# A change to a kernel

A Trainium2 kernel in raw Bass. Each change is traced through the code before it is run; then its result is given, and at the end why.

## The inputs

From the reference program:

~~~python
D_MODEL = 1024
BATCH = 1
SEQ = 512
DEPTH = 1
CHUNK = 64
PLE_DIM = 256
SB_HEADS = 8
SB_HEAD_DIM = 64
SB_WIDTH = SB_HEADS * SB_HEAD_DIM
SGU_GROUPS = 8
SGU_WIDTH = 512
SGU_GROUP_DIM = SGU_WIDTH // SGU_GROUPS
SGU_BLOCK = 128
QBLK = 128
N_EXPERTS = 32
TOP_K = 4
D_EXPERT = 1024
SWIGLU_ALPHA = 1.702
SWIGLU_LIMIT = 7.0
MOE_BLOCK = 128
EPS = 1e-6
SPLITS = (SB_WIDTH, SB_WIDTH, SB_WIDTH, SGU_WIDTH, SGU_WIDTH, D_MODEL, D_MODEL)
IN_COLS = sum(SPLITS)
kernel_name = 'hybrid_stickbreak_sgu_moe_block'
_drawn_inputs = setup_inputs
def setup_inputs(seed: int = 0) -> dict:
    key = jax.random.key(seed)
    ks = jax.random.split(key, 24)
    f32 = jnp.float32
    nrm = lambda k, shape, s: jax.random.normal(k, shape, f32) * s
    gain = lambda k, shape: 1.0 + 0.02 * jax.random.normal(k, shape, f32)
    return {
        'x': jax.random.normal(ks[0], (BATCH, SEQ, D_MODEL), f32),
        'p': jax.random.normal(ks[1], (DEPTH, BATCH, SEQ, PLE_DIM), f32),
        'g_mix': gain(ks[2], (DEPTH, D_MODEL)),
        'w_in': nrm(ks[3], (DEPTH, D_MODEL, IN_COLS), D_MODEL ** -0.5),
        'w_out_a': nrm(ks[4], (DEPTH, SB_WIDTH, D_MODEL), SB_WIDTH ** -0.5),
        'w_out_b': nrm(ks[5], (DEPTH, SGU_WIDTH, D_MODEL), SGU_WIDTH ** -0.5),
        'w_out': nrm(ks[6], (DEPTH, D_MODEL, D_MODEL), D_MODEL ** -0.5),
        'sgu_norm': gain(ks[7], (DEPTH, SGU_WIDTH)),
        'sgu_w': nrm(ks[8], (DEPTH, SGU_GROUPS, SGU_BLOCK, SGU_BLOCK), SGU_BLOCK ** -0.5),
        'sgu_b': 1.0 + 0.02 * jax.random.normal(ks[9], (DEPTH, SGU_GROUPS, SGU_BLOCK), f32),
        'g_moe': gain(ks[10], (DEPTH, D_MODEL)),
        'w_router': nrm(ks[11], (DEPTH, D_MODEL, N_EXPERTS), D_MODEL ** -0.5),
        'b_router': nrm(ks[12], (DEPTH, N_EXPERTS), 0.01),
        'w1': nrm(ks[13], (DEPTH, N_EXPERTS, D_MODEL, 2 * D_EXPERT), D_MODEL ** -0.5),
        'b1': nrm(ks[14], (DEPTH, N_EXPERTS, 2 * D_EXPERT), 0.02),
        'w2': nrm(ks[15], (DEPTH, N_EXPERTS, D_EXPERT, D_MODEL), D_EXPERT ** -0.5),
        'b2': nrm(ks[16], (DEPTH, N_EXPERTS, D_MODEL), 0.02),
        'g_ple': gain(ks[17], (DEPTH, D_MODEL)),
        'w_ple_gate': nrm(ks[18], (DEPTH, D_MODEL, D_MODEL), D_MODEL ** -0.5),
        'w_ple_proj': nrm(ks[19], (DEPTH, PLE_DIM, D_MODEL), PLE_DIM ** -0.5),
        'g_final': gain(ks[20], (D_MODEL,)),
    }
def setup_inputs(seed=0):
    import zlib
    import numpy as np
    out = dict(_drawn_inputs(seed))
    spreads = {}
    factors = {'b1': 6.145, 'b2': 7.048, 'g_ple': 45.33, 'g_final': 8.691}
    for name, (base, spread) in spreads.items():
        noise = np.random.default_rng([zlib.crc32(name.encode()), seed]).standard_normal(out[name].shape)
        drawn = base * np.exp(spread * noise) if base else spread * noise
        out[name] = jnp.asarray(drawn.astype(out[name].dtype))
    for name, factor in factors.items():
        out[name] = (out[name] * factor).astype(out[name].dtype)
    return out
~~~

## The kernel

This version passes the check below. Parts that the changes do not touch are left out, as marked.

~~~python
from contextlib import ExitStack
import concourse.bass as bass
from concourse import mybir
ALU = mybir.AluOpType
ACT = mybir.ActivationFunctionType
F32 = mybir.dt.float32
BF16 = mybir.dt.bfloat16
I32 = mybir.dt.int32
U32 = mybir.dt.uint32
AX_X = mybir.AxisListType.X
P = 128
EPS = 1e-6
SWIGLU_ALPHA = 1.702
SWIGLU_LIMIT = 7.0
TOP_K = 4
SLOTS = 64
SGU_CHUNK = 64
def hybrid_block(nc, x, p, g_mix, w_in, w_out_a, w_out_b, w_out, sgu_norm, sgu_w, sgu_b, g_moe, w_router,
                 b_router, w1, b1, w2, b2, g_ple, w_ple_gate, w_ple_proj, g_final, out, dbg=None):
    T, D = x.shape[1], x.shape[2]
    NT = T // P
    KD = D // P
    WIDTH = w_out_a.shape[1]
    KW = WIDTH // P
    HD = 64
    HP = WIDTH // (2 * HD)
    GROUPS = sgu_w.shape[1]
    E = w_router.shape[2]
    DE = w2.shape[2]
    PLE = p.shape[3]
    KP = PLE // P
    MAX_BLOCKS = (E * (SLOTS - 1) + T * TOP_K) // SLOTS
    NG = MAX_BLOCKS + 1
    ROWS = T + SLOTS
    CH = KD * WIDTH
    assert CH == 4096 and D == 1024 and DE == 1024 and NT == 4 and E == 32
    with ExitStack() as ctx:
        def sb(name, shape, dt=F32):
            return ctx.enter_context(nc.sbuf_tensor(name, shape, dt))
        def sem(name):
            return ctx.enter_context(nc.semaphore(name))
        c_rows = nc.dram_tensor("c_rows", (T, D), F32).ap()
        acc_rows = nc.dram_tensor("acc_rows", (ROWS, D), F32).ap()
        pp_rows = nc.dram_tensor("pp_rows", (T, D), F32).ap()
# ... lines 45 to 47 left out
        def chunk(i, lo=0, n=CH):
            return arena[:, i * CH + lo:i * CH + lo + n]
# ... lines 50 to 88 left out
        small = sb("small", [P, 64])
# ... lines 90 to 100 left out
        side_i = sb("side_i", [P, E + 1], I32)
        perm_i = sb("perm_i", [P, E + 1], I32)
        g_idx = sb("g_idx", [SLOTS, 1], I32)
        s_idx = sb("s_idx", [P, 1], I32)
# ... lines 105 to 107 left out
        ATT = (NT + 3 + 2 + 1) * P
# ... lines 109 to 127 left out
        heavy = sb("heavy", [P, 6, E])
        n_heavy = sb("n_heavy", [P, 8])
        zeros_e = sb("zeros_e", [P, E])
        posm = sb("posm", [P, NT, E])
        pos = sb("pos", [P, NT * TOP_K])
        pos_i = sb("pos_i", [P, 3, NT * TOP_K], I32)
        pos_f = lg[:, 0, 0:2 * NT * TOP_K].rearrange("p (a j) -> p a j", a=2)
        load_i = pos_i[:, :, :].rearrange("p a j -> p (a j)")[:, 0:E]
        tab_t = mask[:, :, :].rearrange("p (a t) e -> p a (t e)", a=2)
        ps = ctx.enter_context(nc.psum_tensor("ps", [P, 8, 512], F32))
        place_sums = ps[:, 1, 0:3 * E + 1]
        s = {n: sem(n) for n in (
            "g_mix_in", "small_in", "g_bc_in", "wm_in", "bias_in", "x_again", "const_dve", "const_pool", "ident_ok",
            "sq_done", "rms_ok", "sqrt_done", "xn_ok", "xT_tr", "aT_act", "aT_dve", "wm_tr", "wmT_ok",
            "unit_done", "evac_act", "evac_dve", "z_done", "tri_done",
            "abs_ok", "ln_ok", "exp_ok", "sp_ok", "sp_masked", "w_ok", "w_masked",
            "ln_stats", "ln_std", "vs_ok", "ob_ok", "ob_tmp", "merged_ok", "oa_ok",
            "h_ok", "h_sq", "h_var", "h_std", "c_ok", "c_tr", "cT_ok", "logit_done", "c_written", "acc_done",
            "top_ok", "gexp_ok", "mask_ok", "rank_done", "route_ok", "place_ok", "place_done", "table_done", "first_ok", "tables_ok",
            "dve_step", "act_step", "pool_step", "bias_ok",
            "tx_done", "xg_in", "xT_ok", "hA_done", "hB_done", "glu_ok", "sig_ok", "act_ok",
            "tA_done", "actT_ok", "mm2lo_done", "y_done", "y_ok", "y_free", "sel_ok", "moe_step", "tx_turn", "dma_turn", "load_turn",
            "p_in", "p_tr", "pT_ok", "pp_done", "pp_ok", "pp_written", "pp_in", "t_sq", "t_var", "t_std", "t_rec",
            "h_tr", "hT_act", "hT_dve",
            "pg_done", "pg_sig", "h2_ok", "f_sq", "f_var", "f_std", "out_ok", "out_written",
        )}
        w1_in = [sem(f"w1_in_{j}") for j in range(4)]
        w2lo_in = [sem(f"w2lo_in_{j}") for j in range(2)]
        w2hi_in = [sem(f"w2hi_in_{j}") for j in range(2)]
        x_in = [sem(f"x_in_{t}") for t in range(NT)]
        ring_in = {c: sem(f"ring_in_{c}") for c in (2, 3, 6, 7)}
        GROUP_BUF = {"q": 2, "k": 3, "v": 6, "vs": 7, "u": 2, "ga0": 3, "ga1": 6, "gb0": 7, "gb1": 2,
                     "woa": 3, "wob": 2, "wo0": 7, "wo1": 6}
        LOAD_ORDER = ["q", "k", "v", "vs", "u", "ga0", "ga1", "gb0", "gb1", "woa", "wo1", "wo0", "wob"]
        COLS = {"q": 0, "k": 1, "v": 2, "u": 3, "vs": 4, "ga0": 5, "ga1": 6, "gb0": 7, "gb1": 8}
        fill = [(g, j) for g in ("vs", "u", "ga0", "ga1", "gb0", "gb1") for j in range(4)]
        units = [(g, j) for g in ("q", "k", "v") for j in range(4)]
        pe_plan = [("unit", u) for u in units]
        PER = len(fill) // HP // 2
        for hp in range(HP):
# ... lines 168 to 176 left out
        pe_plan += [("unit", ("woa", j)) for j in range(KD)] + [("unit", ("wob", j)) for j in range(KD)]
        units = [a for k, a in pe_plan if k == "unit"]
        MIX_UNITS = len(units)
        units += [("wo", j) for j in range(2 * NT)]
        ON_ACT = ("q", "v", "vs", "u", "ga0", "ga1", "gb0", "gb1", "out")
        evac_of, counts = {}, {"evac_act": 0, "evac_dve": 0}
        for u in units:
            e = "evac_act" if u[0] in ON_ACT else "evac_dve"
            counts[e] += 1
            evac_of[u] = (e, counts[e])
        unit_no = {u: i + 1 for i, u in enumerate(units)}
        def unit_bank(u):
            return ps[:, 6 + (unit_no[u] - 1) % 2, :]
        last_unit = {g: (g, 3) for g in COLS} | {"woa": ("woa", KD - 1), "wob": ("wob", KD - 1)}
        ring_count = {}
        seen = {c: 0 for c in ring_in}
        prev_in_buf, last_of = {}, {}
        for g in LOAD_ORDER:
            c = GROUP_BUF[g]
            seen[c] += 1
            ring_count[g] = 16 * seen[c]
            prev_in_buf[g] = last_of.get(c)
            last_of[c] = g
        def tr_bank(t):
            return 6 * (t % 2)
        def logit_ps(t):
            return ps[:, 3 if t == NT - 1 else 2, t * E:(t + 1) * E]
        def ring_wait(eng, g):
            eng.wait_ge(ring_in[GROUP_BUF[g]], ring_count[g])
        OFF = {0: 0, 1: 512, 3: 896, 2: 1024}
        w_in_v = w_in[0].rearrange("(k p) n -> p k n", p=P)
        def ring_view(g, k=KD):
            return chunk(GROUP_BUF[g]).rearrange("p (k n) -> p k n", k=k)
        x_v = x[0].rearrange("(t p) d -> p t d", p=P)
        out_v = out[0].rearrange("(t p) d -> p t d", p=P)
        w1_v = w1[0].rearrange("e (k p) n -> p e k n", p=P)
        w2_v = w2[0].rearrange("e (k p) n -> p e k n", p=P)
        wproj = chunk(10, 0, 2048).rearrange("p (k n) -> p k n", k=KP)
        p_sb = chunk(10, 2048, 1024).rearrange("p (t c) -> p t c", t=NT)
        pT = chunk(10, 3072, 1024).rearrange("p (k t) -> p k t", k=KP)
        pp_out = chunk(7).rearrange("p (t n) -> p t n", t=NT)
        wg = w1_buf[:, 0, 0]
        pp = chunk(8).rearrange("p (t n) -> p t n", t=NT)
        gf_bc = chunk(2, 0, 1024)
        hf = chunk(4).rearrange("p (t c) -> p t c", t=NT)
        hT = [chunk(5, 1024 * t, 1024).rearrange("p (k t) -> p k t", k=KD) for t in range(NT)]
        outs_sb = chunk(6).rearrange("p (t c) -> p t c", t=NT)
        sg = [chunk(7, 1024 * i, 1024) for i in range(2)]
        wg_in = [sem(f"wg_in_{n}") for n in range(2)]
        acc_in = [sem(f"acc_in_{t}") for t in range(NT)]
        block = ctx.enter_context(nc.Block())
        @block.sync
        def _(sp):
            def load_group(g):
# ... lines 231 to 234 left out
                elif g in ("woa", "wob"):
                    w = w_out_a if g == "woa" else w_out_b
                    src = w[0].rearrange("(k p) n -> p k n", p=P)
                else:
                    n = int(g[2])
                    src = w_out[0].rearrange("(k p) n -> p k n", p=P)[:, 4 * n:4 * n + 4, :]
# ... lines 241 to 244 left out
            with nc.allow_non_contiguous_dma(reason="gains by feature on partitions: 20 kB once"):
                sp.dma_start(g_mix_c[:], g_mix[0].rearrange("(k p) -> p k", p=P)).then_inc(s["g_mix_in"], 16)
            load_group(LOAD_ORDER[0])
            with nc.allow_non_contiguous_dma(reason="gains by feature on partitions: 20 kB once"):
                sp.dma_start(sgu_g_c[:], sgu_norm[0].rearrange("(k p) -> p k", p=P)).then_inc(s["small_in"], 16)
                sp.dma_start(g_ple_c[:], g_ple[0].rearrange("(k p) -> p k", p=P)).then_inc(s["small_in"], 16)
            for j in range(GROUPS):
                sp.dma_start(sgu_b_bc[64 * (j % 2):64 * (j % 2) + 64, j // 2, :],
                             sgu_b[0, j:j + 1, :].to_broadcast([64, P])).then_inc(s["small_in"], 16)
            sp.dma_start(b_router_bc[:], b_router[0:1, :].to_broadcast([P, E])).then_inc(s["small_in"], 16)
            sp.dma_start(w_router_sb[:], w_router[0].rearrange("(k p) e -> p k e", p=P)).then_inc(s["small_in"], 16)
            sp.dma_start(wm_raw, sgu_w[0].rearrange("g t s -> t g s")).then_inc(s["wm_in"], 16)
            for g in LOAD_ORDER[1:4]:
                load_group(g)
            sp.dma_start(g_moe_bc[:], g_moe[0:1, :].to_broadcast([P, D])).then_inc(s["g_bc_in"], 16)
            for i in range(3):
                sp.dma_start(bias_f32[32 * i:32 * i + 32, 0:2 * DE], b1[0]).then_inc(s["bias_in"], 16)
                sp.dma_start(bias_f32[32 * i:32 * i + 32, 2 * DE:3 * DE], b2[0]).then_inc(s["bias_in"], 16)
            for g in LOAD_ORDER[4:-1]:
                load_group(g)
            sp.wait_ge(s["unit_done"], unit_no[("out", HP - 1)])
            for t in range(NT):
                sp.dma_start(xs[:, t, :], x_v[:, t, :]).then_inc(s["x_again"], 16)
            load_group(LOAD_ORDER[-1])
            sp.wait_ge(s["ob_ok"], GROUPS // 2)
            sp.dma_start(wproj, w_ple_proj[0].rearrange("(k p) n -> p k n", p=P)).then_inc(s["p_in"], 16)
            sp.dma_start(p_sb, p[0, 0].rearrange("(t p) d -> p t d", p=P)).then_inc(s["p_in"], 16)
            def arrival(j, n):
                if j < 8:
                    return w1_in[j % 4], 16 * (2 * n + j // 4 + 1)
                return (w2lo_in if j < 10 else w2hi_in)[j % 2], 16 * (n + 1)
            def load_piece(j, e, side):
                k = slice(2 * (j % 4), 2 * (j % 4) + 2)
                if j < 8:
                    dst = w1_buf[:, side, j // 4, k, :]
                    src = w1_v[:, e, k, DE * (j // 4):DE * (j // 4 + 1)]
                else:
                    h2 = slice(2 * (j % 2), 2 * (j % 2) + 2)
                    dst = w2lo_buf[:, side, h2, :] if j < 10 else w2hi_buf[:, h2, :]
                    src = w2_v[:, e, 2 * (j - 8):2 * (j - 8) + 2, :]
                sp.dma_start(dst, src).then_inc(arrival(j, 0)[0], 16)
            def load_first(js, e, ahead=3):
                for i, j in enumerate(js):
                    if i >= ahead:
                        sp.wait_ge(*arrival(js[i - ahead], e))
                    load_piece(j, e, e)
            sp.wait_ge(s["merged_ok"], KD)
            sp.wait_ge(s["unit_done"], unit_no[("wob", KD - 1)])
            load_first(range(10), 0)
            sp.wait_ge(s["unit_done"], len(units))
            load_first((0, 1, 4, 5), 1, 2)
            sp.wait_ge(s["acc_done"], 16 * (NT + 1))
            sp.wait_ge(s["c_ok"], NT)
            load_first((2, 3), 1)
            for t in range(NT):
                sp.wait_ge(s["pp_ok"], t + 1)
                sp.dma_start(pp_rows_v[:, t, :], pp_out[:, t, :]).then_inc(s["pp_written"], 16)
            sp.wait_ge(s["xg_in"], 16)
            sp.wait_ge(s["pp_written"], 16 * NT)
            sp.wait_ge(s["tables_ok"], 1)
            load_first(range(6, 10), 1)
            first_expert = sp.value_load(perm_i[0:1, 0:1], min_val=0, max_val=1)
            for j in (10, 11):
                load_piece(j, first_expert, None)
            with sp.Fori(2, E) as pos_:
                two_back = sp.value_load(cum_i[0:1, bass.ds(pos_ - 1, 1)], min_val=1, max_val=MAX_BLOCKS)
                last_expert = sp.value_load(perm_i[0:1, bass.ds(pos_ - 1, 1)], min_val=0, max_val=E - 1)
                expert = sp.value_load(perm_i[0:1, bass.ds(pos_, 1)], min_val=0, max_val=E - 1)
                side = sp.value_load(side_i[0:1, bass.ds(pos_, 1)], min_val=0, max_val=1)
                AT = 4
                order = [(j, pos_) for j in range(AT)] + [(j, pos_ - 1) for j in (10, 11)] + \
                    [(j, pos_) for j in range(AT, 10)]
                seq = [(j, p_ - 1) for j, p_ in order[-3:]] + order
                for i, (j, p_) in enumerate(order):
                    if j == 0:
                        sp.wait_ge(s["hA_done"], two_back)
# ... lines 321 to 324 left out
                    elif j == 10:
                        sp.wait_ge(s["y_done"], two_back)
                    sp.wait_ge(*arrival(*seq[i]))
                    sp.sem_inc(s["load_turn"], 1)
                    load_piece(j, expert if j < 10 else last_expert, side)
            last_expert = sp.value_load(perm_i[0:1, E - 1:E], min_val=0, max_val=E - 1)
            one_back = sp.value_load(cum_i[0:1, E - 1:E], min_val=1, max_val=MAX_BLOCKS)
            sp.wait_ge(s["y_done"], one_back)
            sp.sem_inc(s["load_turn"], 1)
            for j in (10, 11):
                load_piece(j, last_expert, None)
            nb = sp.value_load(cum_i[0:1, E:E + 1], min_val=1, max_val=MAX_BLOCKS)
            wg_v = w_ple_gate[0].rearrange("(k p) n -> p k n", p=P)
            sp.wait_ge(s["hA_done"], nb)
# ... lines 339 to 353 left out
        def _(pe):
            def wait_unit_bank(u):
                n = unit_no[u]
                if n > 2:
                    e, c = evac_of[units[n - 3]]
                    pe.wait_ge(s[e], c)
            pe.wait_ge(s["ident_ok"], 1)
            for t in range(NT):
                pe.wait_ge(s["xn_ok"], t + 1)
                for k in range(KD):
                    last = pe.transpose(ps[:, k, t * P:(t + 1) * P], xs[:, t, k * P:(k + 1) * P], ident[:, :])
            last.then_inc(s["xT_tr"], 1)
            pe.wait_ge(s["aT_act"], KD // 2)
            pe.wait_ge(s["aT_dve"], KD // 2)
            def product_T(u, w, j, rhs, nk):
                for k in range(nk):
                    last = pe.matmul(unit_bank(u), w[:, k, j * P:(j + 1) * P], rhs[:, k, :],
                                     start=(k == 0), stop=(k == nk - 1))
                return last
            def unit(u):
                g, j = u
                wait_unit_bank(u)
                if g in ("q", "k", "u", "ga0", "ga1", "gb0", "gb1"):
                    if j == 0:
                        ring_wait(pe, g)
                    last = product_T(u, ring_view(g), j, aT, KD)
                elif g in ("v", "vs"):
                    if j == 0:
                        ring_wait(pe, g)
                    w = ring_view(g)
                    for k in range(KD):
                        last = pe.matmul(unit_bank(u), aT[:, k, j * P:(j + 1) * P], w[:, k, :],
                                         start=(k == 0), stop=(k == KD - 1))
                elif g == "out":
                    pe.wait_ge(s["w_masked"], 2 * (j + 1))
                    for t in range(NT):
                        for i in range(2):
                            last = pe.matmul(unit_bank(u)[HD * i:HD * i + HD, t * P:],
                                             v[:, t, (2 * j + i) * HD:(2 * j + i + 1) * HD],
                                             att_e[i][:, OFF[t]:OFF[t] + (NT - t) * P],
                                             start=(t == 0), stop=(t == NT - 1), skip_group_check=True)
                elif g == "sv":
                    pe.wait_ge(s["vs_ok"], NT)
                    pe.wait_ge(s["wmT_ok"], 1)
                    for t in range(NT):
                        for i in range(2):
                            last = pe.matmul(unit_bank(u)[64 * i:64 * i + 64, t * P:(t + 1) * P],
                                             vs[:, t, (2 * j + i) * 64:(2 * j + i + 1) * 64],
                                             wmT[:, 2 * j + i, :], start=True, stop=True, skip_group_check=True)
                elif g == "woa":
                    if j == 0:
                        ring_wait(pe, g)
                        e, c = evac_of[("out", HP - 1)]
                        pe.wait_ge(s[e], c)
                    last = product_T(u, ring_view(g, KW), j, oaT, KW)
                elif g == "wob":
                    if j == 0:
                        ring_wait(pe, g)
                        pe.wait_ge(s["ob_ok"], GROUPS // 2)
                    last = product_T(u, ring_view(g, KW), j, obT, KW)
                else:
                    t, n = j // 2, j % 2
                    if j == 0:
                        ring_wait(pe, "wo0")
                        ring_wait(pe, "wo1")
                        pe.wait_ge(s["merged_ok"], KD)
                    for k in range(KD):
                        last = pe.matmul(unit_bank(u), merged[:, k, t * P:(t + 1) * P],
                                         ring_view(f"wo{k // 4}", 4)[:, k % 4, n * 512:(n + 1) * 512],
                                         start=(k == 0), stop=(k == KD - 1))
                last.then_inc(s["unit_done"], 1)
            for kind, a in pe_plan:
                if kind == "unit":
                    unit(a)
                    if a == ("q", 3):
                        pe.wait_ge(s["wm_in"], 16)
                        for g in range(GROUPS):
                            last = pe.transpose(ps[:, g // 4, (g % 4) * P:(g % 4 + 1) * P], wm_raw[:, g, :], ident[:, :])
# ... lines 432 to 466 left out
            def c_transposes(t):
                pe.wait_ge(s["c_ok"], t + 1)
                for k in range(KD):
                    last = pe.transpose(ps[:, k // 4, (k % 4) * P:(k % 4 + 1) * P], xs[:, t, k * P:(k + 1) * P],
                                        ident[:, :])
                last.then_inc(s["c_tr"], 1)
            def logits(t):
                pe.wait_ge(s["cT_ok"], t + 1)
                for k in range(KD):
                    last = pe.matmul(logit_ps(t), cT[:, k, :], w_router_sb[:, k, :],
                                     start=(k == 0), stop=(k == KD - 1))
                last.then_inc(s["logit_done"], 1)
# ... lines 479 to 500 left out
            for t in range(NT):
                for t2 in range(t + 1):
                    pe.matmul(ps[:, 2, t * E:(t + 1) * E], (upper_b if t2 == t else ones_b)[:, :], mask_b[:, t2, :],
                              start=(t2 == 0), stop=(t2 == t))
            for t in range(NT):
                last = pe.matmul(ps[:, 2, NT * E:(NT + 1) * E], ones_b[:, :], mask_b[:, t, :],
                                 start=(t == 0), stop=(t == NT - 1))
            last.then_inc(s["rank_done"], 1)
            def projection(t, n):
                if n == 0 and t > 1:
                    pe.wait_ge(s["pp_ok"], t - 1)
                for k in range(KP):
                    last = pe.matmul(ps[:, 4 + 2 * (t % 2) + n, :], pT[:, k, t * P:(t + 1) * P],
                                     wproj[:, k, n * 512:(n + 1) * 512], start=(k == 0), stop=(k == KP - 1))
                if n == 1:
                    last.then_inc(s["pp_done"], 1)
            def table(t):
                pe.wait_ge(s["route_ok"], t + 1)
                for j in range(TOP_K * t, TOP_K * t + TOP_K):
                    for half in range(2):
                        last = pe.matmul(ps[64 * half:64 * half + 64, 0, 0:2 * NG], route[:, j, 0:SLOTS],
                                         route[:, j, SLOTS:SLOTS + 2 * NG], start=(j == 0),
                                         stop=(j == NT * TOP_K - 1), skip_group_check=True)
                return last
            pe.wait_ge(s["pT_ok"], 1)
            projection(0, 0)
            projection(0, 1)
            projection(1, 0)
            pe.wait_ge(s["place_ok"], 1)
            pe.matmul(place_sums, neg1[0:E, :], place_terms[0:E, :], start=True, stop=True).then_inc(s["place_done"], 1)
            projection(1, 1)
            projection(2, 0)
            projection(2, 1)
            table(0)
            projection(3, 0)
            table(1)
            projection(3, 1)
            table(2)
            table(3).then_inc(s["table_done"], 1)
            def x_transposes():
                for k in range(KD):
                    last = pe.transpose(ps[:, 3, k * SLOTS:(k + 1) * SLOTS], xg[0:SLOTS, k * P:(k + 1) * P],
                                        ident[0:SLOTS, 0:SLOTS])
                last.then_inc(s["tx_done"], 1)
            def act_transposes(g, b):
                pe.wait_ge(s["act_ok"], 2 * g + b + 1)
                for c in range(2):
                    last = pe.transpose(ps[:, 4 + b, c * P:(c + 1) * P], glu[:, b, c * P:(c + 1) * P], ident[:, :])
                last.then_inc(s["tA_done"], 1)
            def experts_block(g, e, n_load, side):
                pe.wait_ge(s["sel_ok"], e + 1)
                pe.wait_ge(s["xT_ok"], g + 1)
                for b in range(2):
# ... lines 554 to 557 left out
                    for k in range(KD):
                        if b == 1 and k == 4:
                            act_transposes(g, 0)
                        if k % 2 == 0:
                            pe.wait_ge(w1_in[k // 2], 32 * n_load + 16 * (b + 1))
                        for half in range(2):
                            last = pe.matmul(ps[64 * half:64 * half + 64, b, :], xT[:, k, :],
                                             w1_buf[:, side, b, k, 512 * half:512 * half + 512],
                                             start=False, stop=(k == KD - 1), skip_group_check=True)
                    last.then_inc(s["hA_done" if b == 0 else "hB_done"], 1)
                pe.wait_ge(s["xg_in"], 16 * g + 32)
                pe.sem_inc(s["tx_turn"], 1)
                x_transposes()
                pe.wait_ge(s["y_ok"], g + 1)
                for half in range(2):
                    col = 2 * DE + 512 * half
                    pe.matmul(ps[64 * half:64 * half + 64, 2, :], sel_cur[:, side, :],
                              bias_sb[:, col:col + 512], start=True, stop=False, skip_group_check=True)
                for b in range(2):
                    pe.wait_ge(s["actT_ok"], 2 * g + b + 1)
                    w2 = (w2lo_buf[:, side], w2hi_buf)[b]
                    for k in range(4):
                        if b == 0 and k == 2:
                            act_transposes(g, 1)
                        if k % 2 == 0:
                            if b == 0:
                                pe.wait_ge(w2lo_in[k // 2], 16 * n_load + 16)
                            else:
                                pe.wait_ge(w2hi_in[k // 2], 16 * e + 16)
                        for half in range(2):
                            last = pe.matmul(ps[64 * half:64 * half + 64, 2, :],
                                             actT[:, b, k % 2, 64 * (k // 2):64 * (k // 2) + 64],
                                             w2[:, k, 512 * half:512 * half + 512],
                                             start=False, stop=(b == 1 and k == 3), skip_group_check=True)
                    last.then_inc(s["mm2lo_done" if b == 0 else "y_done"], 1)
            def expert(e, before_first):
                first = pe.value_load(cum_i[0:1, bass.ds(e, 1)], min_val=0, max_val=MAX_BLOCKS)
                end = pe.value_load(cum_i[0:1, bass.ds(e + 1, 1)], min_val=1, max_val=MAX_BLOCKS)
                n_load = pe.value_load(load_i[0:1, bass.ds(e, 1)], min_val=0, max_val=E - 1)
                side = pe.value_load(side_i[0:1, bass.ds(e, 1)], min_val=0, max_val=1)
                before_first()
                with pe.If(side == 0):
                    with pe.Fori(first, end) as g:
                        experts_block(g, e, n_load, 0)
                with pe.Else():
                    with pe.Fori(first, end) as g:
                        experts_block(g, e, n_load, 1)
            def first_transposes():
                pe.wait_ge(s["xg_in"], 16)
                x_transposes()
            pe.wait_ge(s["tables_ok"], 1)
            expert(0, first_transposes)
            with pe.Fori(1, E) as e:
                expert(e, lambda: None)
            def h_transposes(t):
                pe.wait_ge(acc_in[t], 16)
                if t > 1:
                    pe.wait_ge(s["hT_act"], t - 1)
                    pe.wait_ge(s["hT_dve"], t - 1)
                for k in range(KD):
                    last = pe.transpose(ps[:, tr_bank(t) + k // 4, (k % 4) * P:(k % 4 + 1) * P],
                                        hf[:, t, k * P:(k + 1) * P], ident[:, :])
                last.then_inc(s["h_tr"], 1)
            def gate(t):
                pe.wait_ge(s["hT_act"], t + 1)
                pe.wait_ge(s["hT_dve"], t + 1)
                for n in range(2):
                    if t == 0:
                        pe.wait_ge(wg_in[n], 16)
                    if t:
                        pe.wait_ge(s["pg_sig"], 2 * (t - 1) + n + 1)
                    for k in range(KD):
                        last = pe.matmul(ps[:, 2 + n, :], hT[t][:, k, :], wg[:, k, n * 512:(n + 1) * 512],
                                         start=(k == 0), stop=(k == KD - 1))
                    last.then_inc(s["pg_done"], 1)
            h_transposes(0)
            for t in range(NT):
                if t + 1 < NT:
                    h_transposes(t + 1)
                gate(t)
        @block.scalar
        def _(act):
            for t in range(NT):
                act.wait_ge(x_in[t], 16)
                act.activation(junk, xs[:, t, :], ACT.Square, accum_out=small[:, t:t + 1]).then_inc(s["sq_done"], 1)
                act.wait_ge(s["rms_ok"], t + 1)
                act.activation(small[:, 4 + t:5 + t], small[:, 4 + t:5 + t], ACT.Sqrt).then_inc(s["sqrt_done"], 1)
            act.wait_ge(s["g_mix_in"], 16)
            act.wait_ge(s["xT_tr"], 1)
            for k in range(0, KD, 2):
                act.activation(aT[:, k, :], ps[:, k, :], ACT.Copy, scale=g_mix_c[:, k:k + 1]).then_inc(s["aT_act"], 1)
            def evac(u):
                g, j = u
                act.wait_ge(s["unit_done"], unit_no[u])
                bank = unit_bank(u)
                if g == "q":
                    ins = act.activation(qT[:, j, :], bank, ACT.Copy, scale=float(HD) ** -0.5)
                elif g == "v":
                    ins = act.activation(v[:, j, :], bank, ACT.Copy)
                elif g == "out":
                    ins = act.activation(oaT[:, j, :], bank, ACT.Copy)
                elif g == "vs":
                    ins = act.activation(vs[:, j, :], bank, ACT.Gelu_apprx_tanh)
                elif g == "u":
                    ins = act.activation(uT[:, j, :], bank, ACT.Gelu_apprx_tanh)
                else:
                    if g == "gb0" and j == 0:
                        act.wait_ge(s["bias_ok"], 1)
                    dst = gateA if g[1] == "a" else gateB
                    ins = act.activation(dst[:, 4 * int(g[2]) + j, :], bank, ACT.Exp, scale=-1.0)
                ins.then_inc(s["evac_act"], 1)
            for kind, a in pe_plan:
# ... lines 670 to 688 left out
                elif kind == "ln":
                    act.wait_ge(s["ln_stats"], 1)
                    act.activation(small[:, 12:16], small[:, 8:12], ACT.Sqrt).then_inc(s["ln_std"], 1)
            def square_h(t):
                act.wait_ge(s["h_ok"], 2 * (t + 1))
                act.activation(ps[:, 4:6, :].rearrange("p b n -> p (b n)"), h[:, t, :], ACT.Square,
                               accum_out=small[:, 20 + t:21 + t]).then_inc(s["h_sq"], 1)
                act.wait_ge(s["h_var"], t + 1)
                act.activation(small[:, 28 + t:29 + t], small[:, 24 + t:25 + t], ACT.Sqrt).then_inc(s["h_std"], 1)
            def cT_copy(t):
                act.wait_ge(s["c_tr"], t + 1)
                act.activation(cT[:, :, :].rearrange("p k t -> p (k t)"), ps[:, 0:2, :].rearrange("p b n -> p (b n)"),
                               ACT.Copy).then_inc(s["cT_ok"], 1)
# ... lines 702 to 722 left out
            def x_copy():
                act.activation(xT[:, :, :].rearrange("p k s -> p (k s)"), ps[:, 3, :], ACT.Copy).then_inc(s["xT_ok"], 1)
            act.wait_ge(s["tx_done"], 1)
            x_copy()
            n_all = act.value_load(cum_i[0:1, E:E + 1], min_val=1, max_val=MAX_BLOCKS)
            with act.Fori(0, n_all) as g:
                for b in range(2):
# ... lines 730 to 737 left out
            def hT_copy(t):
                act.wait_ge(s["h_tr"], t + 1)
                for k in range(KD // 2):
                    last = act.activation(hT[t][:, k, :], ps[:, tr_bank(t), k * P:(k + 1) * P], ACT.Copy,
                                          scale=g_ple_c[:, k:k + 1])
                last.then_inc(s["hT_act"], 1)
            hT_copy(0)
            hT_copy(1)
            for t in range(NT):
# ... lines 747 to 749 left out
                act.activation(ps[:, 4:6, :].rearrange("p b n -> p (b n)"), hf[:, t, :], ACT.Square,
                               accum_out=small[:, 32 + t:33 + t]).then_inc(s["t_sq"], 1)
            act.wait_ge(s["t_var"], 1)
            act.activation(small[:, 40:40 + NT], small[:, 36:36 + NT], ACT.Sqrt).then_inc(s["t_std"], 1)
            act.wait_ge(s["t_rec"], 1)
            for t in range(NT):
                for n in range(2):
                    act.wait_ge(s["pg_done"], 2 * t + n + 1)
                    act.activation(sg[t % 2][:, 512 * n:512 * n + 512], ps[:, 2 + n, :], ACT.Sigmoid,
                                   scale=small[:, 32 + t:33 + t]).then_inc(s["pg_sig"], 1)
                    if n == 0 and t + 2 < NT:
                        hT_copy(t + 2)
                if t == NT - 1:
                    act.activation(small[:, 56:57], small[:, 36:37], ACT.Sqrt)
                for n in range(2):
                    act.wait_ge(s["h2_ok"], 2 * t + n + 1)
                    act.activation(ps[:, 4 + n, :], hf[:, t, 512 * n:512 * n + 512], ACT.Square,
                                   accum_out=small[:, 44 + 2 * n:45 + 2 * n]).then_inc(s["f_sq"], 1)
                act.wait_ge(s["f_var"], t + 1)
                act.activation(small[:, 52 + t:53 + t], small[:, 48 + t:49 + t], ACT.Sqrt).then_inc(s["f_std"], 1)
        @block.vector
        def _(dve):
            done = [0]
            def link(ins):
                done[0] += 1
                ins.then_inc(s["dve_step"], 1)
                dve.wait_ge(s["dve_step"], done[0])
            link(dve.memset(zeros_e[:], 0.0))
            for t in range(NT):
                dve.wait_ge(s["sq_done"], t + 1)
                dve.tensor_scalar(small[:, 4 + t:5 + t], small[:, t:t + 1], 1.0 / D, EPS, ALU.mult,
                                  ALU.add).then_inc(s["rms_ok"], 1)
                dve.wait_ge(s["sqrt_done"], t + 1)
                link(dve.reciprocal(small[:, 16 + t:17 + t], small[:, 4 + t:5 + t]))
                dve.tensor_scalar(xs[:, t, :], xs[:, t, :], small[:, 16 + t:17 + t], None,
                                  ALU.mult).then_inc(s["xn_ok"], 1)
            dve.wait_ge(s["g_mix_in"], 16)
            dve.wait_ge(s["xT_tr"], 1)
            for k in range(1, KD, 2):
                dve.tensor_scalar(aT[:, k, :], ps[:, k, :], g_mix_c[:, k:k + 1], None, ALU.mult).then_inc(s["aT_dve"], 1)
            dve.wait_ge(s["small_in"], 16 * (4 + GROUPS))
            dve.wait_ge(s["wm_tr"], 1)
            link(dve.tensor_copy(wmT[:, :, :].rearrange("p g t -> p (g t)"),
                                 ps[:, 0:2, :].rearrange("p b n -> p (b n)")))
            dve.memset(wmT[SGU_CHUNK:P, :, 0:SGU_CHUNK], 0.0).then_inc(s["wmT_ok"], 1)
            def evac(u):
                g, j = u
                dve.wait_ge(s["unit_done"], unit_no[u])
                bank = unit_bank(u)
                if g == "k":
                    dve.tensor_copy(kT[:, j, :], bank).then_inc(s["evac_dve"], 1)
                elif g == "sv":
                    b3 = bank.rearrange("p (t n) -> p t n", t=NT)
                    bias = sgu_b_bc[:, j:j + 1, :].to_broadcast([P, NT, P])
                    link(dve.scalar_tensor_tensor(out=b3, in0=b3, scalar=sgu_g_c[:, j:j + 1], in1=bias,
                                                  op0=ALU.mult, op1=ALU.add))
                    e, c = evac_of[("u", j)]
                    dve.wait_ge(s[e], c)
                    link(dve.tensor_tensor(obT[:, j, :], bank, uT[:, j, :], ALU.mult))
                    dve.sem_inc(s["ob_ok"], 1)
                    dve.sem_inc(s["evac_dve"], 1)
                elif g in ("woa", "wob"):
                    gt = gateA if g == "woa" else gateB
                    link(dve.tensor_tensor(gt[:, j, :], gt[:, j, :], bank, ALU.mult))
                    dve.sem_inc(s["evac_dve"], 1)
                    if g == "wob":
                        dve.tensor_tensor(merged[:, j, :], gateA[:, j, :], gateB[:, j, :],
                                          ALU.add).then_inc(s["merged_ok"], 1)
            def sigmoid(u):
                g, j = u
                e, c = evac_of[u]
                dve.wait_ge(s[e], c)
                gt = (gateA if g[1] == "a" else gateB)[:, 4 * int(g[2]) + j, :]
                link(dve.tensor_scalar(gt, gt, 1.0, None, ALU.add))
                link(dve.reciprocal(gt, gt))
            for kind, a in pe_plan:
# ... lines 826 to 829 left out
                elif kind == "unit" and a == ("vs", 3):
                    dve.wait_ge(s["evac_act"], evac_of[a][1])
                    for t in range(NT):
                        link(dve.bn_stats(bn6[:, t, :], vs[:, t, :]))
                        link(dve.bn_aggr(bn2[:, t, :], bn6[:, t, :]))
                    dve.tensor_scalar(small[:, 8:12], bn2[:, :, 1], EPS, None, ALU.add).then_inc(s["ln_stats"], 1)
                elif kind == "ln":
                    dve.wait_ge(s["ln_std"], 1)
                    link(dve.reciprocal(small[:, 56:60], small[:, 12:16]))
                    for t in range(NT):
                        dve.tensor_scalar(vs[:, t, :], vs[:, t, :], bn2[:, t, 0:1], small[:, 56 + t:57 + t],
                                          ALU.subtract, ALU.mult).then_inc(s["vs_ok"], 1)
                elif kind == "z":
                    zs = [ps[:, 3 * i:3 * i + 3, :].rearrange("p b n -> p (b n)")[:, 0:ATT] for i in range(2)]
                    for i in range(2):
                        dve.wait_ge(s["ln_ok"], 2 * a + i + 1)
                        dve.scalar_tensor_tensor(out=att_s[i], in0=zs[i], scalar=0.0, in1=att_e[i],
                                                 op0=ALU.max, op1=ALU.add).then_inc(s["sp_ok"], 1)
            dve.wait_ge(s["x_again"], 16 * NT)
            dve.wait_ge(s["g_bc_in"], 16)
            for t in range(NT):
                for n in range(2):
# ... lines 852 to 862 left out
                dve.scalar_tensor_tensor(out=xs[:, t, :], in0=h[:, t, :], scalar=small[:, 60 + t % 2:61 + t % 2],
                                         in1=g_moe_bc[:, :], op0=ALU.mult, op1=ALU.mult).then_inc(s["c_ok"], 1)
            dve.wait_ge(s["const_pool"], 1)
            link(dve.tensor_copy(iota_f[:, :], iota_i[:, :]))
            for ts in (range(NT - 1), range(NT - 1, NT)):
# ... lines 868 to 874 left out
                link(last)
                dve.tensor_scalar(nmax[:, sl], top_v[:, sl, 0], -1.0, None, ALU.mult).then_inc(s["top_ok"], 1)
                for t in ts:
                    last = dve.max_index(top_i[:, t, :], top_v[:, t, :], lg[:, t, :])
# ... lines 879 to 946 left out
            for t in range(NT):
# ... lines 948 to 954 left out
                link(dve.tensor_tensor(route[:, ks, SLOTS + NG:SLOTS + 2 * NG], hot,
                                       gates[:, t, :].unsqueeze(2).to_broadcast(shape), ALU.mult))
                dve.tensor_scalar(hot, hot, tok1_f[:, t:t + 1], None, ALU.mult).then_inc(s["route_ok"], 1)
            dve.tensor_scalar(cum_i[:, :], place_sums[:, E:2 * E + 1], -1.0, None, ALU.mult)
            link(dve.tensor_scalar(cum_f[:, 0:E], place_sums[:, 2 * E + 1:3 * E + 1], -1.0, -1.0, ALU.mult, ALU.add))
# ... lines 960 to 975 left out
            STEPS = 10
            def experts_block(g):
                for b in range(2):
                    hh = ps[:, b, :].rearrange("p (n two) -> p n two", two=2)
                    dve.wait_ge(s["hA_done" if b == 0 else "hB_done"], g + 1)
                    dve.tensor_scalar(glu[:, b, :], hh[:, :, 0], SWIGLU_LIMIT, None, ALU.min).then_inc(s["glu_ok"], 1)
                    dve.tensor_scalar(lin[:, b, :], hh[:, :, 1], SWIGLU_LIMIT, -SWIGLU_LIMIT, ALU.min,
                                      ALU.max).then_inc(s["moe_step"], 1)
# ... lines 984 to 992 left out
            def selector(e):
                side = dve.value_load(side_i[0:1, bass.ds(e, 1)], min_val=0, max_val=1)
                expert = dve.value_load(perm_i[0:1, bass.ds(e, 1)], min_val=0, max_val=E - 1)
                dve.tensor_copy(sel_cur[:, bass.ds(side, 1), :].rearrange("p o s -> p (o s)"),
                                sel_sb[:, bass.ds(expert, 1)].to_broadcast([96, SLOTS])).then_inc(s["sel_ok"], 1)
# ... lines 998 to 1004 left out
            def hT_copy(t):
                dve.wait_ge(s["h_tr"], t + 1)
                for k in range(KD // 2, KD):
                    last = dve.tensor_scalar(hT[t][:, k, :], ps[:, tr_bank(t) + 1, (k % 4) * P:(k % 4 + 1) * P],
                                             g_ple_c[:, k:k + 1], None, ALU.mult)
                last.then_inc(s["hT_dve"], 1)
# ... lines 1011 to 1015 left out
            dve.wait_ge(s["t_std"], 1)
            dve.reciprocal(small[:, 32:32 + NT], small[:, 40:40 + NT]).then_inc(s["t_rec"], 1)
            for t in range(NT):
                if 2 <= t + 1 < NT:
# ... lines 1020 to 1038 left out
        def _(pool):
            done = [0]
            def link(ins):
                done[0] += 1
                ins.then_inc(s["pool_step"], 1)
                pool.wait_ge(s["pool_step"], done[0])
            link(pool.memset(ident[:], 0.0))
            pool.affine_select(out=ident[:], in_=ident[:], pattern=[[-1, P]], compare_op=ALU.not_equal, fill=1.0,
                               base=0, channel_multiplier=1).then_inc(s["ident_ok"], 1)
            pool.memset(neg1[:], -1.0)
            pool.memset(tri[:], -1.0)
# ... lines 1050 to 1068 left out
            pool.sem_inc(s["const_pool"], 1)
            pool.wait_ge(s["bias_in"], 16 * 6)
            link(pool.tensor_copy(bias_sb[:, :], bias_f32[0:96, :]))
            for j in (1, 2):
# ... lines 1073 to 1078 left out
            def mask_diagonals(a):
                for t in range(NT):
                    d = a[:, OFF[t]:OFF[t] + P]
                    last = pool.affine_select(out=d, in_=d, pattern=[[1, P]], compare_op=ALU.is_gt, fill=0.0,
                                              base=0, channel_multiplier=-1)
                return last
# ... lines 1085 to 1102 left out
            def gather():
                pool.indirect_dma_start(out=xg[0:SLOTS, :], out_offset=None, in_=c_rows,
                                        in_offset=bass.IndirectOffsetOnAxis(ap=g_idx[:, 0:1], axis=0),
                                        ).then_inc(s["xg_in"], 16)
# ... lines 1107 to 1111 left out
            def gather_next(g, n):
                pool.wait_ge(s["tx_done"], g + 1)
                pool.tensor_copy(g_idx[:, :], tok_idx[0:SLOTS, bass.ds(g + 1, 1)]).then_inc(s["pool_step"], 1)
                pool.wait_ge(s["pool_step"], base + n)
                pool.sem_inc(s["dma_turn"], 1)
                gather()
            def scatter(g, n):
                pool.wait_ge(s["acc_done"], 16 * g + 16 * (NT + 1))
                pool.tensor_copy(s_idx[:, :], dst_idx[:, bass.ds(g, 1)]).then_inc(s["pool_step"], 1)
                pool.wait_ge(s["pool_step"], base + n)
                pool.wait_ge(s["y_ok"], g + 2)
                pool.sem_inc(s["dma_turn"], 1)
                pool.indirect_dma_start(out=acc_halves, out_offset=bass.IndirectOffsetOnAxis(ap=s_idx[:, 0:1], axis=0),
                                        in_=y_sb[:, :], in_offset=None, compute_op=ALU.add).then_inc(s["acc_done"], 16)
            gather_next(0, 1)
            n_all = pool.value_load(cum_i[0:1, E:E + 1], min_val=E, max_val=MAX_BLOCKS)
# ... lines 1128 to 1131 left out
_INS = ["x", "p", "g_mix", "w_in", "w_out_a", "w_out_b", "w_out", "sgu_norm", "sgu_w", "sgu_b", "g_moe", "w_router",
        "b_router", "w1", "b1", "w2", "b2", "g_ple", "w_ple_gate", "w_ple_proj", "g_final"]
def kernel(**inputs):
# ... lines 1135 to 1140 left out
    for name in _INS:
        a = _np.ascontiguousarray(inputs[name])
        arrays[f"in_{name}_dram"] = a
        args.append(nc.dram_tensor(f"in_{name}_dram", a.shape, _mybir.dt.from_np(a.dtype), kind="ExternalInput").ap())
    shape = inputs["x"].shape
    args.append(nc.dram_tensor("out_0_dram", shape, _mybir.dt.float32, kind="ExternalOutput").ap())
# ... lines 1147 to 1150 left out
~~~

## The check

Each version is built for the chip and then run in the instruction-level simulator with its race detector on. The run must end, and the outputs must be finite and agree with the reference within bounds. A version can fail by a data race, a semaphore race, a deadlock, NaN or inf, wrong values, a read of memory that it has not written, or a refusal by the build. The simulator fills memory that was never written with NaN and refuses most reads of bytes that still belong to an earlier tile.

## Change 1, to the kernel above

~~~diff
--- before.py
+++ after.py
@@ -137,7 +137,7 @@
         ps = ctx.enter_context(nc.psum_tensor("ps", [P, 8, 512], F32))
         place_sums = ps[:, 1, 0:3 * E + 1]
         s = {n: sem(n) for n in (
-            "g_mix_in", "small_in", "g_bc_in", "wm_in", "bias_in", "x_again", "const_dve", "const_pool", "ident_ok",
+            "g_mix_in", "eps_ok", "small_in", "g_bc_in", "wm_in", "bias_in", "x_again", "const_dve", "const_pool", "ident_ok",
             "sq_done", "rms_ok", "sqrt_done", "xn_ok", "xT_tr", "aT_act", "aT_dve", "wm_tr", "wmT_ok",
             "unit_done", "evac_act", "evac_dve", "z_done", "tri_done",
             "abs_ok", "ln_ok", "exp_ok", "sp_ok", "sp_masked", "w_ok", "w_masked",
@@ -363,10 +363,10 @@
                 for k in range(KD):
                     last = pe.transpose(ps[:, k, t * P:(t + 1) * P], xs[:, t, k * P:(k + 1) * P], ident[:, :])
             last.then_inc(s["xT_tr"], 1)
-            pe.wait_ge(s["aT_act"], KD // 2)
-            pe.wait_ge(s["aT_dve"], KD // 2)
             def product_T(u, w, j, rhs, nk):
                 for k in range(nk):
+                    if u == units[0]:
+                        pe.wait_ge(s["aT_dve" if k % 2 else "aT_act"], k // 2 + 1)
                     last = pe.matmul(unit_bank(u), w[:, k, j * P:(j + 1) * P], rhs[:, k, :],
                                      start=(k == 0), stop=(k == nk - 1))
                 return last
@@ -530,13 +530,13 @@
             pe.matmul(place_sums, neg1[0:E, :], place_terms[0:E, :], start=True, stop=True).then_inc(s["place_done"], 1)
             projection(1, 1)
             projection(2, 0)
+            table(0)
             projection(2, 1)
-            table(0)
-            projection(3, 0)
             table(1)
-            projection(3, 1)
             table(2)
             table(3).then_inc(s["table_done"], 1)
+            projection(3, 0)
+            projection(3, 1)
             def x_transposes():
                 for k in range(KD):
                     last = pe.transpose(ps[:, 3, k * SLOTS:(k + 1) * SLOTS], xg[0:SLOTS, k * P:(k + 1) * P],
@@ -637,6 +637,8 @@
                 gate(t)
         @block.scalar
         def _(act):
+            act.wait_ge(s["eps_ok"], 1)
+            act.activation(small[:, 56:57], small[:, 57:58], ACT.Sqrt)
             for t in range(NT):
                 act.wait_ge(x_in[t], 16)
                 act.activation(junk, xs[:, t, :], ACT.Square, accum_out=small[:, t:t + 1]).then_inc(s["sq_done"], 1)
@@ -774,6 +776,7 @@
                 done[0] += 1
                 ins.then_inc(s["dve_step"], 1)
                 dve.wait_ge(s["dve_step"], done[0])
+            dve.memset(small[:, 57:58], 1.0).then_inc(s["eps_ok"], 1)
             link(dve.memset(zeros_e[:], 0.0))
             for t in range(NT):
                 dve.wait_ge(s["sq_done"], t + 1)
~~~

### Trace

1. Hunks, in order.
- H1 adds semaphore `eps_ok`.
- H2 removes PE's waits `aT_act >= 4` and `aT_dve >= 4` after the x transposes. Inside `product_T`, for `units[0]` only, a wait on `aT_act` or `aT_dve` at `k // 2 + 1` precedes each matmul. It touches `aT`, PSUM banks 0 to 7 and `unit_bank`.
- H3 reorders `table(t)` (bank 0) and `projection(t, n)` (banks 4 to 7), with `route_ok`, `pp_ok`, `pp_done`, `table_done`.
- H4 adds an ACT wait on `eps_ok` and a Sqrt from `small[:, 57:58]` to `small[:, 56:57]`.
- H5 adds a DVE memset of `small[:, 57:58]` with `then_inc(eps_ok, 1)`.

2. H2, who holds the banks. The transposes write `ps[:, k, t * P:(t + 1) * P]` for k = 0..7 and t = 0..3, so all eight banks are full, columns 0 to 511. `xT_tr` follows the last one. ACT then reads `ps[:, k, :]` for k = 0, 2, 4, 6 into `aT[:, k, :]`, raising `aT_act` to 1, 2, 3, 4. DVE reads k = 1, 3, 5, 7, raising `aT_dve` to 1, 2, 3, 4. Bank 6 is read by ACT's fourth copy and bank 7 by DVE's fourth.

3. H2, the first unit. `pe_plan` begins with `("q", 0)`, so `units[0] = ("q", 0)` and `unit_no = 1`. `unit_bank` gives `ps[:, 6 + (1 - 1) % 2, :]`, bank 6. `wait_unit_bank` acts only `if n > 2`, so it waits on nothing. `ring_wait(pe, "q")` covers only the weight DMA.

4. Are the reads of `aT` covered? k = 0 waits `aT_act >= 1`, k = 1 `aT_dve >= 1`, k = 4 `aT_act >= 3`, k = 6 `aT_act >= 4`, k = 7 `aT_dve >= 4`. Each count belongs to the copy that writes `aT[:, k, :]`, and each increment is attached to that copy. The moving operand is ready at every k.

5. Is the output bank free? The removed waits also kept PE out of banks 6 and 7 until they were drained. The k = 0 matmul has `start=True` and writes all of bank 6, 128 partitions by 512 columns, after only `aT_act >= 1`. ACT's read `act.activation(aT[:, k, :], ps[:, k, :], ...)` for k = 6 completes at `aT_act = 4`, and PE first waits for 4 at k = 6. The waits before the matmuls k = 0..5 reach at most `aT_act >= 3` and `aT_dve >= 3`. DVE's copies wait only on `g_mix_in` and `xT_tr`, so they carry no order from ACT's fourth copy. In the other direction, ACT's k = 6 copy waits on nothing that PE raises after `xT_tr`. Six PE writes into bank 6 and ACT's read of it are therefore unordered. The Trainium skill, "PSUM — Partial Sum Buffer", states that a TensorE write and a ScalarE read in one bank and quadrant collide without arbitration. The overwrite could also put q partial sums into `aT[:, 6, :]`.

6. Bank 7. Unit `("q", 1)` has `unit_no = 2` and bank 7. PE passed `aT_dve >= 4` at k = 7 of the first unit, so DVE's read of bank 7 is complete before it.

7. H3, accumulation. `table` accumulates in `ps[64 * half:64 * half + 64, 0, 0:2 * NG]`, with NG = (32·63 + 2048) // 64 + 1 = 64, so 128 columns. The tables keep the order 0, 1, 2, 3, and `start` stays at j = 0. Projections use banks `4 + 2 * (t % 2) + n`, so no `start=True` of theirs clears bits in bank 0.

8. H3, waits. `table(0)` now waits `route_ok >= 1` before `projection(2, 1)`, and `table(3)` waits `route_ok >= 4` before `projection(3, 0)`, which waits `pp_ok >= 2`. A cycle needs `route_ok` to depend on `pp_done` 3 or 4. The lines that wait on `pp_done` and raise `pp_ok` are left out. `pp_done` still counts t = 0..3 in order. `table_done` no longer follows `projection(3, n)`, and its waiters are left out too.

9. H4 and H5. The memset is DVE's first instruction and writes column 57, and ACT waits `eps_ok >= 1` before reading it, so the read is of written bytes, sqrt(1.0) = 1.0. Both operands are fp32 SBUF `[128, 1]`, legal for ScalarE. The next ACT instruction writes `junk` and `small[:, 0:1]`, different bytes. The next writer of columns 56 and 57 is `dve.reciprocal(small[:, 56:60], small[:, 12:16])`, behind `ln_std`, which a much later ACT Sqrt raises. DVE also waits earlier on `sq_done` from the ACT instruction that follows the new Sqrt. `eps_ok` has one increment and one wait.

10. Weighing. Steps 4, 6, 7 and 9 close, and step 8 rests on unseen lines and comes later in the run. Step 5 comes at the first matmul of the kernel, and the missing order holds on every schedule: no semaphore links the write to bank 6 with ACT's fourth copy. Wrong values in `aT[:, 6, :]` would be a consequence. The race detector should report a data race on PSUM bank 6.

Verdict before the run: it fails with a data race (chance of passing: 3 in 100).

### Result

The version failed with a data race.

~~~text
PsumBankConflict: PSUM bank conflict (core 0): PE WRITE(ps) and the earlier Activation READ(ps) both use PSUM bank 6, partitions 0-31, and nothing orders them: the earlier instruction is Activation instruction #13 and engine PE is only synchronized with Activation instructions through #10.
Prior Instruction I-2109 : ACT Activation out=[dt.float32@arena_set+3072:[[45056, 128], [1, 512]]] in=[dt.float32@ps_set+3072:[[4096, 128], [1, 512]], 0, dt.float32@g_mix_c_set+6:[[8, 128], [1, 1]], 0] func=ActivationFunctionType.Copy  update:S[aT_act]++1
Current Instruction I-514 :  PE Matmult wait:S[aT_act]>=1 out=[dt.float32@ps_set+3072:[[4096, 128], [1, 512]]] in=[dt.float32@arena_set:[[45056, 128], [1, 512]], dt.float32@arena_set+8192:[[45056, 128], [1, 128]]] start_tensor_calc=True stop_tensor_calc=False tile_size=(128, 128) tile_position=(0, 0) 
~~~

## Trying a fix

Step 5 found this: the message's PE WRITE is the k = 0 matmul of ("q", 0), released by `aT_act` >= 1 (Activation #10). The Activation READ, #13, is the k = 6 copy of bank 6. Copying that bank first lets an early count cover it.

~~~diff
--- before.py
+++ after.py
@@ -367,5 +367,5 @@
                 for k in range(nk):
                     if u == units[0]:
-                        pe.wait_ge(s["aT_dve" if k % 2 else "aT_act"], k // 2 + 1)
+                        pe.wait_ge(s["aT_dve" if k % 2 else "aT_act"], min(KD // 2, k // 2 + 2 - k % 2))
                     last = pe.matmul(unit_bank(u), w[:, k, j * P:(j + 1) * P], rhs[:, k, :],
                                      start=(k == 0), stop=(k == nk - 1))
@@ -647,5 +647,5 @@
             act.wait_ge(s["g_mix_in"], 16)
             act.wait_ge(s["xT_tr"], 1)
-            for k in range(0, KD, 2):
+            for k in (KD - 2, *range(0, KD - 2, 2)):
                 act.activation(aT[:, k, :], ps[:, k, :], ACT.Copy, scale=g_mix_c[:, k:k + 1]).then_inc(s["aT_act"], 1)
             def evac(u):
~~~

ACT now copies k = 6, 0, 2, 4, so `aT_act` >= 2 before the first matmul covers both bank 6's read and `aT[:, 0, :]`. Even k then wait for 2, 3, 4, 4 and odd k for `aT_dve` 1, 2, 3, 4, within the four increments each. The remaining risk is the reordered tables and projections: left-out waits on `pp_done` or `table_done` could hide a deadlock, though the bank use printed looks disjoint. Chance of passing: 85 in 100.

The patched version passed the check.

The run confirms that bank 6 is ordered and that the kernel ends with correct outputs; it was not run on a chip. The patch cures the fault and keeps per-operand waits. The first matmul now waits for two ScalarE copies instead of one. Waiting for `aT_act` 4 before that matmul would also order bank 6, but would hold it for all four. The reordered tables and the new Sqrt passed along with it, neither tested alone.

## Why change 1 failed

The rule is in the message and in the Trainium skill, "PSUM — Partial Sum Buffer": accesses of two engines to one bank and quadrant need a semaphore order between them, whichever SBUF operands are ready. The removed `pe.wait_ge(s["aT_act"], KD // 2)` gave that order before the change.

A chip is exposed too (not run): by that page an overlap raises `PSUM_COLLISION` and can corrupt the read, and an early matmul can overwrite the source of `aT[:, 6, :]`.

The trace in hindsight. Step 5 decided it, with steps 2 and 3 supplying the bank. The failing run stopped at the race, and its message names the Activation READ as the earlier access, so the corruption of `aT[:, 6, :]` that step 5 held possible was not observed.

Step 8 rested on left-out lines for `pp_ok` and `table_done`. The failing run reported bank 6 first and left that doubt open. The patched version keeps the reordered `table` and `projection` calls and the new Sqrt of step 9, and it passed, so no deadlock or second fault showed in the simulator.

To carry over. When one wait for a whole PSUM evacuation is split into per-operand waits before each matmul, check, for each bank that the matmuls write, which copy drains it, and that this copy is ordered before the first write there. Waits that cover the SBUF operands do not by themselves free the output bank.
